# A change to a kernel

A Trainium2 kernel in raw Bass. Each change is traced through the code before it is run; then its result is given, and at the end why.

## The inputs

From the reference program:

~~~python
D_MODEL = 1024
BATCH = 1
SEQ = 256
DEPTH = 1
SSM_WIDTH = D_MODEL // 2
SSM_GROUP = 16
SSM_GROUPS = SSM_WIDTH // SSM_GROUP
SSM_STATE = 64
DT_MIN = 1e-3
DT_MAX = 1e-1
ATTN_HEADS = 8
HEAD_DIM = 64
ATTN_WIDTH = ATTN_HEADS * HEAD_DIM
MOBA_BLOCK = 256
MOBA_TOPK = 3
Q_CHUNK = 64
ROPE_THETA = 500000.0
ROT_DIM = HEAD_DIM // 4
IN_WIDTH = SSM_WIDTH + 3 * ATTN_WIDTH + 2 * D_MODEL
N_EXPERTS = 32
TOP_K = 4
D_FF = D_MODEL
SWIGLU_LIMIT = 7.0
SWIGLU_ALPHA = 1.702
EXPERT_ROWS = 256
RMS_EPS = 1e-5
kernel_name = 'hybrid_s5_moba_moe_block'
_drawn_inputs = setup_inputs
def setup_inputs(seed: int = 0) -> dict:
    key = jax.random.key(seed)
    ks = jax.random.split(key, 32)
    f32 = jnp.float32
    L, D, G, P, C = DEPTH, D_MODEL, SSM_GROUPS, SSM_STATE, SSM_GROUP
    def nrm(k, shape, scale):
        return jax.random.normal(k, shape, f32) * scale
    u01 = jax.random.uniform(ks[8], (L, G), f32)
    return {
        'x': nrm(ks[0], (BATCH, SEQ, D), 1.0),
        'c': nrm(ks[1], (BATCH, D), 1.0),
        'w_ada': nrm(ks[2], (L, D, 6 * D), D ** -0.5),
        'b_ada': nrm(ks[3], (L, 6 * D), 0.01),
        'g_mix': 1.0 + nrm(ks[4], (L, D), 0.01),
        'w_in': nrm(ks[5], (L, D, IN_WIDTH), D ** -0.5),
        'ssm_a_re': -0.5 + nrm(ks[6], (L, G, P), 0.01),
        'ssm_a_im': math.pi * jnp.arange(P, dtype=f32) + nrm(ks[7], (L, G, P), 0.01),
        'ssm_log_dt': math.log(DT_MIN) + u01 * (math.log(DT_MAX) - math.log(DT_MIN)),
        'ssm_b_re': nrm(ks[9], (L, G, P, C), (2 * C) ** -0.5),
        'ssm_b_im': nrm(ks[10], (L, G, P, C), (2 * C) ** -0.5),
        'ssm_c_re': nrm(ks[11], (L, G, C, P), (2 * P) ** -0.5),
        'ssm_c_im': nrm(ks[12], (L, G, C, P), (2 * P) ** -0.5),
        'ssm_d': nrm(ks[13], (L, SSM_WIDTH), 1.0),
        'w_glu': nrm(ks[14], (L, SSM_WIDTH, 2 * D), SSM_WIDTH ** -0.5),
        'w_attn_o': nrm(ks[15], (L, ATTN_WIDTH, D), ATTN_WIDTH ** -0.5),
        'w_out': nrm(ks[16], (L, D, D), D ** -0.5),
        'g_ffn': 1.0 + nrm(ks[17], (L, D), 0.01),
        'w_router': nrm(ks[18], (L, D, N_EXPERTS), D ** -0.5),
        'b_router': nrm(ks[19], (L, N_EXPERTS), 0.01),
        'w_gu': nrm(ks[20], (L, N_EXPERTS, D, 2 * D_FF), D ** -0.5),
        'b_gu': nrm(ks[21], (L, N_EXPERTS, 2 * D_FF), 0.01),
        'w_down': nrm(ks[22], (L, N_EXPERTS, D_FF, D), D_FF ** -0.5),
        'b_down': nrm(ks[23], (L, N_EXPERTS, D), 0.01),
        'g_final': 1.0 + nrm(ks[24], (D,), 0.01),
    }
def setup_inputs(seed=0):
    import zlib
    import numpy as np
    out = dict(_drawn_inputs(seed))
    spreads = {}
    factors = {'g_mix': 6.193,
     'ssm_a_re': 64.0,
     'ssm_log_dt': 20.947,
     'ssm_b_re': 22.472,
     'ssm_b_im': 32.195,
     'ssm_c_re': 25.152,
     'ssm_c_im': 22.018,
     'b_gu': 40.565,
     'b_down': 56.534,
     'g_final': 33.396,
     'ssm_a_im': 5.989,
     'g_ffn': 6.719,
     'b_router': 6.316}
    for name, (base, spread) in spreads.items():
        noise = np.random.default_rng([zlib.crc32(name.encode()), seed]).standard_normal(out[name].shape)
        drawn = base * np.exp(spread * noise) if base else spread * noise
        out[name] = jnp.asarray(drawn.astype(out[name].dtype))
    for name, factor in factors.items():
        out[name] = (out[name] * factor).astype(out[name].dtype)
    return out
~~~

## The kernel

This version passes the check below. Parts that the changes do not touch are left out, as marked.

~~~python
from contextlib import ExitStack
import numpy as np
import concourse.bass as bass
from concourse import mybir
F32 = mybir.dt.float32
I32 = mybir.dt.int32
ALU = mybir.AluOpType
ACT = mybir.ActivationFunctionType
AX = mybir.AxisListType
P = 128
D = 1024
T = 256
TT = T // P
KD = D // P
W = D // 2
KW = W // P
HEADS, HD = 8, 64
G, N, C = 32, 64, 16
ST = G * N // P
EXPERTS, TOPK = 32, 4
CAP = 64
OVER = 15
ITEMS = EXPERTS + OVER
COLS = ITEMS + 1
SLOTS = 12
SLOT = 2048
EPS = 1e-5
LIMIT, ALPHA = 7.0, 1.702
THETA = 500000.0
HALF = HD // 8
TWO_PI = 2.0 * np.pi
ROUND = 1.5 * 2.0 ** 23
C_TRI, C_SLOT, C_TRI32, C_ID32, C_Q, C_E, C_MB, C_SL = 0, 128, 192, 224, 256, 272, 273, 275
C_COS, C_SIN, C_CAUSAL = 280, 312, 344
C_ALL = 472
C_BIAS = 280
BF16 = mybir.dt.bfloat16
R_C, R_GMIX, R_D, R_ADA, R_WIDE, R_GFFN, R_ALL = 0, 8, 16, 20, 36, 68, 76
RUN = 4
H_COLS, H_SSM, H_ALL = P, P + R_ALL, 2 * P
SH1, SC1, GT1, SH2, SC2, GT2 = (8 * j for j in range(6))
def constants():
    c = np.zeros((P, C_ALL), np.float32)
    p = np.arange(P)
    inv = (1.0 / THETA ** (np.arange(0, 2 * HALF, 2, dtype=np.float32) / (2 * HALF))).astype(np.float32)
    ang = (np.arange(TT, dtype=np.float32)[None, :, None] * P + p.astype(np.float32)[:, None, None]) * inv[np.arange(2 * HALF) % HALF]
    c[:, C_COS:C_COS + 2 * HALF * TT] = np.cos(ang).reshape(P, -1)
    c[:, C_SIN:C_SIN + 2 * HALF * TT] = (np.sin(ang) * np.repeat([-1.0, 1.0], HALF)).reshape(P, -1)
    c[:, C_TRI:C_TRI + P] = p[:, None] < p[None, :]
    past = np.where(p[None, :] <= p[:, None], 0.0, -1e30)
    c[:, C_CAUSAL:C_CAUSAL + P] = past
    c[:, C_SLOT:C_SLOT + CAP] = np.arange(1, CAP + 1)
    e = np.arange(EXPERTS)
    c[:EXPERTS, C_TRI32:C_TRI32 + EXPERTS] = e[:, None] <= e[None, :]
    c[:, C_ID32:C_ID32 + EXPERTS] = (p % EXPERTS)[:, None] == e[None, :]
    c[:, C_SL] = p % CAP + 1
    c[:, C_Q:C_Q + OVER + 1] = np.arange(OVER + 1)
    c[:EXPERTS, C_E] = e
    c[:, C_MB:C_MB + 2] = (p // N)[:, None] == np.arange(2)
    return c
def head_layout(c, g_mix, ssm_d, b_ada, g_ffn, a_re, a_im, log_dt):
    head = np.zeros((P, H_ALL), np.float32)
    head[:, 0:P] = np.eye(P)
    cols = head[:, H_COLS:H_COLS + R_ALL]
    for at, v in ((R_C, c[0]), (R_GMIX, g_mix[0]), (R_D, ssm_d[0]), (R_ADA, b_ada[0, 0:2 * D])):
        cols[:, at:at + v.shape[0] // P] = v.reshape(-1, P).T
    wide = np.concatenate([b_ada[0, 2 * D:6 * D], g_ffn[0]]).reshape(-1, P, RUN)
    cols[:, R_WIDE:R_ALL] = wide.transpose(1, 0, 2).reshape(P, -1)
    for j, v in enumerate((a_re[0], a_im[0], np.repeat(log_dt[0], N))):
        head[:, H_SSM + ST * j:H_SSM + ST * j + ST] = v.reshape(ST, P).T
    return head
def first_layout(w_ada):
    w = w_ada[0, :, 0:2 * D].reshape(KD // 2, 2, P, 2, 2, RUN, P)
    return np.ascontiguousarray(w.transpose(4, 0, 2, 1, 5, 3, 6).reshape(KD, P, SLOT))
def b_layout(b_re, b_im):
    return np.concatenate([b[0].reshape(ST, 2, N, C).transpose(1, 2, 0, 3).reshape(P, ST * C) for b in (b_re, b_im)], axis=1)
def c_layout(c_re, c_im):
    out = np.zeros((2, N, 2, KW, 4, 2, C), np.float32)
    for r, w in enumerate((c_re, c_im)):
        w = w[0].reshape(KW, 4, 2, C, N)
        for q in range(2):
            out[q, :, r, :, :, q, :] = w[:, :, q].transpose(3, 0, 1, 2)
    return out.reshape(P, 2 * KW * P)
def build(nc, x, w_ada, w_in, w_glu, w_attn_o, w_out, w_router, b_router, w_gu, b_gu, w_down, b_down, g_final,
          const, head_in, first_in, b_laid, c_laid, out):
    ctx = ExitStack()
    def sb(name, shape, dt=F32):
        return ctx.enter_context(nc.sbuf_tensor(name, shape, dt))
    def sem(name):
        return ctx.enter_context(nc.semaphore(name))
# ... lines 91 to 93 left out
    hT = sb("hT", [P, KD, T])
    cst = sb("cst", [P, C_BIAS + D])
    ones = sb("ones", [P, P])
    mod = sb("mod", [P, 6 * KD])
    scale1 = sb("scale1", [P, KD])
    scale2 = sb("scale2", [P, KD])
    cond = sb("cond", [P, KD])
    condb = sb("condb", [P, KD, 32])
    stat = sb("stat", [P, 4, TT])
    head = sb("head", [P, H_ALL])
    ident, cols = head[:, 0:P], head[:, H_COLS:H_COLS + R_ALL]
# ... lines 105 to 118 left out
    BT = cut(2 * KW * P).rearrange("p (r m n) -> p r m n", r=2, m=KW)
    CT = cut(2 * KW * P).rearrange("p (r m n) -> p r m n", r=2, m=KW)
# ... lines 121 to 123 left out
    gbT = cut(KD * T).rearrange("p (m t) -> p m t", m=KD)
    z = cut(4 * 512).rearrange("p (b r n) -> p b r n", b=2, r=2)
    gates = z.rearrange("p b r n -> p (b r n)")
    gate_mix, gate_ffn = gates[:, 0:D], gates[:, D:D + D // 2]
    tmp = sb("tmp", [P, 2, 512])
    ptmp = sb("ptmp", [P, 512])
    first_row = [gbT.rearrange("p m t -> p (m t)")[:, 1536 + 256 * half:1792 + 256 * half] for half in range(2)]
    gluT = ecos.rearrange("p s t -> p (s t)")[:, 0:KW * T].rearrange("p (m t) -> p m t", m=KW)
    yaT = ecos.rearrange("p s t -> p (s t)")[:, 1024:3072].rearrange("p (m t) -> p m t", m=KD)
    sigb = ecos.rearrange("p s t -> p (s t)")[:, 3072:4096].rearrange("p (m t) -> p m t", m=KW)
# ... lines 134 to 138 left out
    mx = sb("mx", [P, 2, 8])
    identb, maskb = (condb[:, :, :].rearrange("p k n -> p (k n)").bitcast(BF16)[:, P * j:P * j + P] for j in range(2))
    def xT_bank(k):
        return ps[:, (2, 2, 3, 3, 4, 4, 7, 7)[k], (k % 2) * T:(k % 2) * T + T]
    def x2T_bank(i, k):
        b, n = ((0, k) if k < 4 else (1, k - 4)) if i == 0 else ((4, k) if k < 4 else (1 - k // 6, k % 2))
        return ps[:, b, P * n:P * n + P]
    def wide_order(ap):
        return ap.rearrange("p (a n b) -> p a b n", b=RUN, n=P)
    def down_pair(ap, g):
        return ap.rearrange("p (n q) -> p q n", q=4)[:, 2 * g:2 * g + 2, :]
    def rows_of(ap):
        return ap.rearrange("p (q n) -> p q n", q=2)
    def odd_last(ap):
        return ap.rearrange("p (m b) -> p b m", b=RUN)
# ... lines 154 to 162 left out
    def state(j):
        return sprm[:, j, :] if j < 5 else work[:, j - 5, :]
# ... lines 165 to 200 left out
    ps = ctx.enter_context(nc.psum_tensor("ps", [P, 8, 512], F32))
# ... lines 202 to 205 left out
    w_used = sem("w_used")
# ... lines 207 to 209 left out
    names = """x_in const_in head_in late_in gfin_in out_stored ones_set cond_set sprm_sb Bblk_set
# ... lines 211 to 215 left out
        act_set y_sb pw_up pw_sb pwT_set actT_up actT_sb comb_up comb_add sq3 fin_out
        curve_set angle_set pick_half hg_half up_c gate_s xh_set xr_set xm_set rstd_set
        x_split scale1_set turn turned row_max sqsum2 lnD lnA lnP
        cond_half ada_used Bsum_set mask_set phase_hi scale2_set hgl_up hgl_sb sums_set""".split()
    S = {n: sem(n) for n in names}
    def linker(eng, s):
        count = [0]
        def link(ins):
            count[0] += 1
            ins.then_inc(s, 1)
            eng.wait_ge(s, count[0])
        return link
    def square(eng, link, n, own):
        a, b = ecos[:, own, n // 2:n // 2 + 1], esin[:, own, n // 2:n // 2 + 1]
        c1, s1 = ecos[:, own, n + 1:n + 2], esin[:, own, n + 1:n + 2]
        link(eng.tensor_tensor(c1, a, a, ALU.mult))
        link(eng.tensor_tensor(s1, b, b, ALU.mult))
        link(eng.tensor_tensor(ecos[:, own, n:n + 1], c1, s1, ALU.subtract))
        link(eng.tensor_tensor(c1, a, b, ALU.mult))
        link(eng.tensor_tensor(esin[:, own, n:n + 1], c1, c1, ALU.add))
    def double(eng, link, n, own, scratch):
        w = min(ST // 2, 512 // n)
        for s in range(own.start, own.stop, w):
            shape = [P, w, n - 1]
            cn, sn = (e[:, s:s + w, n:n + 1].to_broadcast(shape) for e in (ecos, esin))
            ct, st = ecos[:, s:s + w, 1:n], esin[:, s:s + w, 1:n]
            t0, t1 = (scratch[r][:, 0:w * (n - 1)].rearrange("p (s t) -> p s t", s=w) for r in range(2))
            link(eng.tensor_tensor(t0, ct, cn, ALU.mult))
            link(eng.tensor_tensor(t1, st, sn, ALU.mult))
            link(eng.tensor_tensor(ecos[:, s:s + w, n + 1:2 * n], t0, t1, ALU.subtract))
            link(eng.tensor_tensor(t0, ct, sn, ALU.mult))
            link(eng.tensor_tensor(t1, st, cn, ALU.mult))
            link(eng.tensor_tensor(esin[:, s:s + w, n + 1:2 * n], t0, t1, ALU.add))
    LOW, HIGH = slice(0, ST // 2), slice(ST // 2, ST)
    def first_phase(eng, link, own):
        link(eng.memset(ecos[:, own, 0:1], 1.0))
        link(eng.memset(esin[:, own, 0:1], 0.0))
        link(eng.tensor_copy(ecos[:, own, 1:2], sprm[:, 1, own].unsqueeze(2)))
        link(eng.tensor_copy(esin[:, own, 1:2], sprm[:, 2, own].unsqueeze(2)))
    def kp(w):
        return w.rearrange("(k p) n -> p k n", p=P)
    ada, win, glu, wao, wo = kp(w_ada[0]), kp(w_in[0]), kp(w_glu[0]), kp(w_attn_o[0]), kp(w_out[0])
    def several(kind, *numbers):
        return [(kind, n) for n in numbers]
    order = several("first", 0, 1, 2, 3) + several("in", 0, 2) + several("first", 4, 5, 6, 7) + several("in", 1, *range(3, 15))
    order += several("ada", 0, 1, 2) + several("in", 15) + several("ada", 3, 4, 5) + several("ao", 0, 1) + several("ada", 6, 7)
    order += several("glu", 0, 1) + several("ada", 8, 9, 10) + several("glu", 2, 3) + several("ada", *range(11, 16)) + several("out", 0, 1, 2, 3)
    place = {o: n for n, o in enumerate(order)}
    PRE = len(order)
    use_order = several("first", 0, 1, 2, 3) + several("in", 0) + several("first", 4, 5, 6, 7) + several("in", 2, 1, *range(3, 16))
    use_order += several("ao", 0, 1) + several("glu", 0, 1, 2, 3) + several("out", 0, 1, 2, 3)
    done = {o: n + 1 for n, o in enumerate(use_order)}
    USED = len(use_order)
    def source(kind, n):
        if kind == "first":
            return first_in[n].rearrange("p (k n) -> p k n", k=2)
        if kind == "ada":
            return ada[:, n % KD:n % KD + 1, 2 * D * (1 + n // KD):2 * D * (2 + n // KD)]
        if kind == "in":
            return win[:, 4 * (n % 2):4 * (n % 2) + 4, W * (n // 2):W * (n // 2) + W]
        if kind == "ao":
            return wao[:, :, W * n:W * n + W]
        if kind == "glu":
            j = (0, 2, 1, 3)[n]
            return glu[:, :, W * j:W * j + W]
        return wo[:, 2 * n:2 * n + 2, :]
    PROJ_BANK = (0, 2, 0, 2, 0, 0, 0, 4)
    TURN_BANK = (2, 0)
    MOD_BANK = {1: 6, 2: 2}
    LAST_BANK = (6, 0)
    GU_PIECES, DN_PIECES = 4, 2
    PASS = GU_PIECES + DN_PIECES
    FINE, AHEAD, HALF_AHEAD, COARSE = 5, 6, 10, 28
    FINE_GU = 16 * 4
    WARM = (12, 5, 5, 2)
    EARLY = 4
# ... lines 292 to 303 left out
    def slot(n, k):
        return held(n).rearrange("p (k n) -> p k n", k=k)
    with nc.Block() as block:
        @block.sync
        def _(sp):
# ... lines 309 to 317 left out
            def load_piece(n):
                kind, number = order[n]
                src = source(kind, number)
                wait_free(n)
                sp.dma_start(slot(n, src.shape[1]), src).then_inc(arrived[n % SLOTS], 16)
# ... lines 323 to 333 left out
            def gu_row(e, par, j, b, s):
                k = 2 * (j % 2) + b
                sp.dma_start(gu_slot(par, j)[:, b:b + 1, :], gu_rows(e)[:, j // 2, k:k + 1]).then_inc(s, 16)
            def dn_two(e, j, b, s):
                sp.dma_start(dn_slot(j)[:, 2 * b:2 * b + 2, :], dn_rows(e)[:, j, 2 * b:2 * b + 2]).then_inc(s, 16)
            def half_gu(e, j, b):
                gu_row(e, e, j, b, gu_in[GU_PIECES * e + j])
            def half_dn(j, b):
                dn_two(0, j, b, dn_in[j])
            for n in range(place["in", 3] + 1):
                load_piece(n)
            sp.dma_start(cst[:, 0:C_ALL], const[:, :]).then_inc(S["const_in"], 16)
            sp.dma_start(b_in.rearrange("p r s c -> p (r s c)"), b_laid[:, :]).then_inc(S["const_in"], 16)
            sp.dma_start(CT.rearrange("p r m n -> p (r m n)"), c_laid[:, :]).then_inc(S["const_in"], 16)
            for n in range(place["in", 3] + 1, place["glu", 0]):
                load_piece(n)
            sp.wait_ge(S["sc_up"], HEADS // 2)
            half_gu(0, 0, 0)
# ... lines 352 to 442 left out
        def _(pe):
            mm = nc.tensor.matmul
            def take(kind, number):
                n = place[kind, number]
                pe.wait_ge(arrived[n % SLOTS], 16 * (n // SLOTS + 1))
                return n
            def warm(n):
                for _ in range(n):
                    mm(ps[:, 7, 0:P], ident, ident, start=True, stop=True, skip_group_check=True)
            pe.wait_ge(S["head_in"], 16)
            warm(WARM[0])
            pe.wait_ge(S["cond_set"], 1)
            def first_products(a):
                half = a // 4
                w = slot(take("first", a), 2 * RUN)
                for kk in range(2):
                    k = 2 * (a % 4) + kk
                    for j in range(RUN):
                        last = mm(ps[32 * j:32 * j + 32, 5 + half, 0:2 * P], condb[:, k, :], w[:, RUN * kk + j, :],
                                  start=(k == 0), stop=(k == KD - 1), skip_group_check=True)
                last.then_inc(w_used, 1)
            def first_columns(half):
                pe.wait_ge(S["modrow_sb"], half + 1)
                for cb in range(2):
                    last = nc.tensor.transpose(ps[:, 5 + half, P * cb:P * cb + P], first_row[half][:, P * cb:P * cb + P], ident)
                last.then_inc(S["modT_up"], 1)
            def x_columns(ks):
                for k in ks:
                    for i in range(TT):
                        last = nc.tensor.transpose(xT_bank(k)[:, P * i:P * i + P], xn_tok[:, i, P * k:P * k + P], ident)
                if ks[-1] % 4 == 3:
                    last.then_inc(S["xT_up"], 1)
            for a in range(3):
                first_products(a)
                if a < 2:
                    warm(WARM[1 + a])
            pe.wait_ge(S["xn1"], TT)
            x_columns(range(4))
            first_products(3)
            x_columns(range(4, 6))
            first_columns(0)
            x_columns(range(6, KD))
            def proj(g, h, part=(0, 1, 2, 3), ms=(0, 1, 2, 3)):
                n = take("in", 2 * g + h)
                w = slot(n, 4)
                b = PROJ_BANK[g]
                if h == 0 and part[0] == 0:
                    if g == 1:
                        pe.wait_ge(S["hD_sb"], 2)
                        pe.wait_ge(S["hA_sb"], 2)
                    elif 1 < g < 4:
                        pe.wait_ge(S["proj_sb"], g - 1)
                        if g == 3:
                            pe.wait_ge(S["turned_sb"], 1)
                    elif g == 4:
                        pe.wait_ge(S["turned_sb"], 2)
                    elif 4 < g < 7:
                        pe.wait_ge(S["proj_sb"], g)
                    elif g == 7:
                        pe.wait_ge(S["scanned"], 8 * KW)
                for kk in part:
                    k = 4 * h + kk
                    if g == 0:
                        pe.wait_ge(S["hA_sb" if k % 4 > 1 else "hD_sb"], 2 * h + k % 2 + 1)
                    if 1 <= g <= 3:
                        for i in range(ms[0] // 2, ms[-1] // 2 + 1):
                            last = mm(ps[:, b + i, :], hT[:, k, P * i:P * i + P], w[:, kk, :], start=(k == 0), stop=(k == KD - 1))
                    else:
                        for m in ms:
                            last = mm(ps[:, b + m // 2, (m % 2) * T:(m % 2) * T + T], w[:, kk, P * m:P * m + P], hT[:, k, :],
                                      start=(k == 0 and m % 2 == 0), stop=(k == KD - 1), skip_group_check=True)
                if part[-1] == 3 and ms[-1] == 3:
                    last.then_inc(w_used, 1)
# ... lines 516 to 539 left out
                                  xs[:, s // 2, r, T * (s % 2):T * (s % 2) + T], start=(r == 0), stop=(r == 1), skip_group_check=True)
                last.then_inc(S["xs_read"], 1)
            def b_columns():
                pe.wait_ge(S["mod1_sb"], 2)
                for r in range(2):
                    pe.wait_ge(S["Bblk_set"], 2 * r + 2)
                    for m in range(KW):
                        last = nc.tensor.transpose(ps[:, 6 + r, P * m:P * m + P],
                                                   Bblk[:, r, 4 * m:4 * m + 4].rearrange("p s q c -> p (s q c)"), ident)
                last.then_inc(S["BT_up"], 1)
            def turned_columns(n):
                pe.wait_ge(S["proj_sb"], 2 + n)
                pe.wait_ge(S["rotated"], n + 1)
                for m in range(KW):
                    for i in range(TT):
                        c0 = (m % 2) * T + P * i
                        last = nc.tensor.transpose(ps[:, TURN_BANK[n] + m // 2, c0:c0 + P], (q_tok, k_tok)[n][:, i, P * m:P * m + P], ident)
                last.then_inc(S["turned_up"], 1)
            HEAD_BANK = (2, 3)
# ... lines 559 to 587 left out
                        last = mm(ps[a:a + HD, 7, P * i:T], v_tok[:, i, HD * n:HD * n + HD], probT[:, h, T * i:T + P * i],
                                  start=(i == 0), stop=(i == 1), skip_group_check=True)
                last.then_inc(S["o_up"], 1)
            proj(0, 0)
            first_products(4)
            for kk in range(3):
                proj(1, 0, (kk,))
                first_products(5 + kk)
            proj(1, 0, (3,), (0, 1))
            first_columns(1)
            proj(1, 0, (3,), (2, 3))
            proj(0, 1)
            proj(1, 1)
            proj(2, 0)
            b_columns()
            turned_columns(0)
# ... lines 604 to 629 left out
                              start=True, stop=True, skip_group_check=True)
                last.then_inc(S["row_up"], 1)
            def modulation_columns(n):
                pe.wait_ge(S["modrow_sb"], 2 + n)
                for cb in range(4):
                    last = nc.tensor.transpose(ps[:, MOD_BANK[n], P * cb:P * cb + P], modrow.rearrange("p (n b) -> p b n", b=RUN)[:, cb, :], ident)
                last.then_inc(S["modT_up"], 1)
# ... lines 637 to 946 left out
        def _(act):
# ... lines 948 to 960 left out
                link(nc.scalar.activation(hT[:, 4 * i:4 * i + 4, :].rearrange("p k t -> p (k t)"), x_tok[:, i, :], ACT.Square,
                                          accum_out=stat[:, 0, i:i + 1]))
            nc.scalar.activation(stat[:, 1, :], stat[:, 0, :], ACT.Sqrt, bias=stat[:, 3, 0:1], scale=1.0 / D).then_inc(S["sq1"], 1)
            def first_row_copy(half):
                act.wait_ge(w_used, done["first", 4 * half + 3])
                nc.scalar.copy(first_row[half], ps[:, 5 + half, 0:T]).then_inc(S["modrow_sb"], 1)
            def first_hidden(half):
                act.wait_ge(S["mod1_sb"], half + 1)
                act.wait_ge(S["scale1_set"], half + 1)
                act.wait_ge(S["xT_up"], half + 1)
                for k in (4 * half + 2, 4 * half + 3):
                    nc.scalar.activation(hT[:, k, :], xT_bank(k), ACT.Identity,
                                         bias=mod[:, SH1 + k:SH1 + k + 1], scale=scale1[:, k:k + 1]).then_inc(S["hA_sb"], 1)
            first_row_copy(0)
            first_hidden(0)
            first_row_copy(1)
            first_hidden(1)
            def projected(g, dst):
                b = PROJ_BANK[g]
                act.wait_ge(w_used, done["in", 2 * g + 1])
                nc.scalar.copy(dst, ps[:, b:b + 2, :].rearrange("p b (m t) -> p (b m) t", t=dst.shape[2])).then_inc(S["proj_sb"], 1)
            def turned(n):
                act.wait_ge(S["turned_up"], n + 1)
                b = TURN_BANK[n]
                nc.scalar.copy((qT, kT)[n], ps[:, b:b + 2, :].rearrange("p b (m t) -> p (b m) t", t=T)).then_inc(S["turned_sb"], 1)
# ... lines 986 to 1034 left out
            def row_copy(n):
                act.wait_ge(S["row_up"], (1, 3)[n - 1])
                if n == 2:
                    act.wait_ge(S["modT_up"], 3)
                nc.scalar.copy(modrow, ps[:, MOD_BANK[n], :]).then_inc(S["modrow_sb"], 1)
            def sigmoid_b(h):
                act.wait_ge(w_used, done["glu", 2 * h + 1])
                if h == 1:
                    act.wait_ge(S["ya_set"], 1)
                b = 6 - 4 * h
                nc.scalar.activation(sigb, ps[:, b:b + 2, :].rearrange("p b (m t) -> p (b m) t", t=T), ACT.Sigmoid).then_inc(S["sigb_set"], 1)
# ... lines 1046 to 1141 left out
            nc.gpsimd.tensor_copy(identb, ident).then_inc(S["mask_set"], 1)
            nc.gpsimd.tensor_copy(maskb, cst[:, C_CAUSAL:C_CAUSAL + P]).then_inc(S["mask_set"], 1)
# ... lines 1144 to 1160 left out
        def _(dve):
            link = linker(dve, S["lnD"])
            V = nc.vector
# ... lines 1164 to 1172 left out
            def mod_group(ap, n):
                return ap[:, 2 * KD * n:2 * KD * (n + 1)].rearrange("p (j c) -> p c j", j=4)
            def modT(bank):
                return ps[:, bank, :].rearrange("p (c j r) -> p c j r", c=4, j=4)[:, :, :, 0]
            def first_part(ap, half):
                return ap[:, 0:2 * KD].rearrange("p (s h j) -> p s h j", s=2, h=2)[:, :, half, :]
            def firstT(half):
                return ps[:, 5 + half, 0:T].rearrange("p (s j r) -> p s j r", s=2, j=4)[:, :, :, 0]
            dve.wait_ge(S["curve_set"], 1)
            V.tensor_tensor(state(5), are, state(13), ALU.mult).then_inc(S["angle_set"], 1)
            link(V.tensor_tensor(state(6), aim, state(13), ALU.mult))
# ... lines 1184 to 1200 left out
            def normalized():
                dve.wait_ge(S["sq1"], 1)
                link(V.reciprocal(stat[:, 2, :], stat[:, 1, :]))
                for i in range(TT):
                    V.tensor_scalar(xn_tok[:, i, :], x_tok[:, i, :], stat[:, 2, i:i + 1], None, ALU.mult).then_inc(S["xn1"], 1)
            def coefficients():
                link(V.tensor_tensor(state(8), state(0), state(1), ALU.mult))
                link(V.tensor_tensor(state(9), state(0), state(2), ALU.mult))
                link(V.tensor_scalar(state(8), state(8), -1.0, None, ALU.add))
                link(V.tensor_tensor(state(11), state(8), are, ALU.mult))
                link(V.tensor_tensor(state(12), state(9), aim, ALU.mult))
                link(V.tensor_tensor(state(11), state(11), state(12), ALU.add))
                link(V.tensor_tensor(state(3), state(11), state(10), ALU.mult))
                link(V.tensor_tensor(state(11), state(9), are, ALU.mult))
                link(V.tensor_tensor(state(12), state(8), aim, ALU.mult))
                link(V.tensor_tensor(state(11), state(11), state(12), ALU.subtract))
                link(V.tensor_tensor(state(4), state(11), state(10), ALU.mult))
            def first_modulation(half):
                dve.wait_ge(S["modT_up"], half + 1)
                V.tensor_tensor(first_part(mod, half), firstT(half), first_part(cols[:, R_ADA:R_ADA + 2 * KD], half),
                                ALU.add).then_inc(S["mod1_sb"], 1)
                dve.wait_ge(S["mod1_sb"], half + 1)
                k4 = slice(4 * half, 4 * half + 4)
                V.scalar_tensor_tensor(scale1[:, k4], mod[:, SC1 + 4 * half:SC1 + 4 * half + 4], 1.0,
                                       cols[:, R_GMIX + 4 * half:R_GMIX + 4 * half + 4], ALU.add, ALU.mult).then_inc(S["scale1_set"], 1)
                dve.wait_ge(S["scale1_set"], half + 1)
                dve.wait_ge(S["xT_up"], half + 1)
                for k in (4 * half, 4 * half + 1):
                    V.tensor_scalar(hT[:, k, :], xT_bank(k), scale1[:, k:k + 1],
                                    mod[:, SH1 + k:SH1 + k + 1], ALU.mult, ALU.add).then_inc(S["hD_sb"], 1)
            def level(n):
                square(V, link, n, LOW)
                double(V, link, n, LOW, (tmp[:, 0], tmp[:, 1]) if n < T // 2 else (ptmp, probs))
            first_phase(V, link, LOW)
            level(2)
            normalized()
            level(4)
            square(V, link, 8, LOW)
            first_modulation(0)
            double(V, link, 8, LOW, (tmp[:, 0], tmp[:, 1]))
            level(16)
            level(32)
            coefficients()
            square(V, link, T // 4, LOW)
            first_modulation(1)
            double(V, link, T // 4, LOW, (tmp[:, 0], tmp[:, 1]))
            dve.wait_ge(S["const_in"], 48)
            cr = sprm[:, 3, :].unsqueeze(2).to_broadcast([P, ST, C])
            ci = sprm[:, 4, :].unsqueeze(2).to_broadcast([P, ST, C])
# ... lines 1250 to 1253 left out
                V.tensor_tensor(b_sum(r), t0, t1, ALU.subtract if r == 0 else ALU.add).then_inc(S["Bsum_set"], 1)
                dve.wait_ge(S["Bsum_set"], r + 1)
            def rotary(n):
                heads = (q_tok, k_tok)[n].rearrange("p i (h d) -> p i h d", d=HD)[:, :, :, 0:2 * HALF]
                t = tmp[:, 0, 0:TT * HEADS * 2 * HALF].rearrange("p (i h e) -> p i h e", i=TT, h=HEADS)
                cos, sin = (cst[:, c:c + 2 * HALF * TT].rearrange("p (i e) -> p i e", i=TT).unsqueeze(2).to_broadcast([P, TT, HEADS, 2 * HALF])
                            for c in (C_COS, C_SIN))
                lower, upper = slice(0, HALF), slice(HALF, 2 * HALF)
                dve.wait_ge(S["proj_sb"], 2 + n)
                link(V.tensor_tensor(t[:, :, :, lower], heads[:, :, :, upper], sin[:, :, :, lower], ALU.mult))
                link(V.tensor_tensor(t[:, :, :, upper], heads[:, :, :, lower], sin[:, :, :, upper], ALU.mult))
                link(V.tensor_tensor(heads, heads, cos, ALU.mult))
                V.tensor_tensor(heads, heads, t, ALU.add).then_inc(S["rotated"], 1)
                dve.wait_ge(S["rotated"], n + 1)
            square(V, link, T // 2, LOW)
            double(V, link, T // 2, slice(0, ST // 4), (ptmp, probs))
            dve.wait_ge(S["Bblk_set"], 4)
            rotary(0)
# ... lines 1272 to 1312 left out
                V.scalar_tensor_tensor(uT[:, m, :], uT[:, m, :], cols[:, R_D + m:R_D + m + 1],
                                       ps[:, 6, (m % 2) * T:(m % 2) * T + T], ALU.mult, ALU.add).then_inc(S["y_skip"], 1)
            def modulation(n):
                dve.wait_ge(S["modT_up"], n + 2)
                V.tensor_tensor(mod_group(mod, n), modT(MOD_BANK[n]), mod_group(cols[:, R_ADA:R_ADA + 6 * KD], n),
                                ALU.add).then_inc(S["mod2_sb"], 1)
                dve.wait_ge(S["mod2_sb"], n)
                if n == 2:
                    V.scalar_tensor_tensor(scale2[:, :], mod[:, SC2:SC2 + KD], 1.0, cols[:, R_GFFN:R_GFFN + KD], ALU.add, ALU.mult).then_inc(S["scale2_set"], 1)
                    dve.wait_ge(S["scale2_set"], 1)
# ... lines 1323 to 1571 left out
_INS = ["x", "w_ada", "w_in", "w_glu", "w_attn_o", "w_out", "w_router", "b_router", "w_gu", "b_gu", "w_down", "b_down", "g_final"]
def kernel(**inputs):
# ... lines 1574 to 1576 left out
    arrays = {f"in_{n}": np.ascontiguousarray(inputs[n]) for n in _INS}
    arrays["in_const"] = constants()
    arrays["in_head"] = head_layout(*(np.asarray(inputs[n]) for n in ("c", "g_mix", "ssm_d", "b_ada", "g_ffn", "ssm_a_re", "ssm_a_im", "ssm_log_dt")))
    arrays["in_first"] = first_layout(np.asarray(inputs["w_ada"]))
    arrays["in_b"] = b_layout(*(np.asarray(inputs[n]) for n in ("ssm_b_re", "ssm_b_im")))
    arrays["in_c"] = c_layout(*(np.asarray(inputs[n]) for n in ("ssm_c_re", "ssm_c_im")))
    args = [nc.dram_tensor(n, a.shape, F32, kind="ExternalInput").ap() for n, a in arrays.items()]
    out = nc.dram_tensor("out_0", (1, T, D), F32, kind="ExternalOutput").ap()
# ... lines 1585 to 1588 left out
~~~

## The check

Each version is built for the chip and then run in the instruction-level simulator with its race detector on. The run must end, and the outputs must be finite and agree with the reference within bounds. A version can fail by a data race, a semaphore race, a deadlock, NaN or inf, wrong values, a read of memory that it has not written, or a refusal by the build. The simulator fills memory that was never written with NaN and refuses most reads of bytes that still belong to an earlier tile. The race detector takes semaphore waits and drains, with what follows from them, as order. Queue order serves between TensorE's matmuls and transposes, except in the row-tile case below; on another engine it does not order a compute instruction's write after an earlier compute instruction's read, whatever the distance. It also counts as data races, when nothing orders them, two engines on one PSUM bank and 32-partition quadrant, reads included; two matmuls from different row tiles of one tiling mode into one bank and quadrant; and two Pool instructions in which different Q7 cores both read or both write the same 16 partitions, the cores being counted from each operand's start partition. A wait on an engine's compute instruction covers its earlier compute instructions. Most reads of SBUF or PSUM bytes last written under another tensor's name are refused, padding included.

## Change 1, to the kernel above

~~~diff
--- before.py
+++ after.py
@@ -70,8 +70,11 @@
         head[:, H_SSM + ST * j:H_SSM + ST * j + ST] = v.reshape(ST, P).T
     return head
 def first_layout(w_ada):
-    w = w_ada[0, :, 0:2 * D].reshape(KD // 2, 2, P, 2, 2, RUN, P)
-    return np.ascontiguousarray(w.transpose(4, 0, 2, 1, 5, 3, 6).reshape(KD, P, SLOT))
+    w = w_ada[0, :, 0:2 * D].reshape(2, 4, P, 2, 4, T)
+    return np.ascontiguousarray(w.transpose(4, 0, 2, 1, 3, 5).reshape(KD, P, SLOT))
+def pair_layout(w_in):
+    w = w_in[0, :, 0:2 * W].reshape(4, 2, P, 2 * W)
+    return np.ascontiguousarray(w.transpose(0, 2, 1, 3).reshape(4, P, SLOT))
 def b_layout(b_re, b_im):
     return np.concatenate([b[0].reshape(ST, 2, N, C).transpose(1, 2, 0, 3).reshape(P, ST * C) for b in (b_re, b_im)], axis=1)
 def c_layout(c_re, c_im):
@@ -82,7 +85,7 @@
             out[q, :, r, :, :, q, :] = w[:, :, q].transpose(3, 0, 1, 2)
     return out.reshape(P, 2 * KW * P)
 def build(nc, x, w_ada, w_in, w_glu, w_attn_o, w_out, w_router, b_router, w_gu, b_gu, w_down, b_down, g_final,
-          const, head_in, first_in, b_laid, c_laid, out):
+          const, head_in, first_in, pair_in, b_laid, c_laid, out):
     ctx = ExitStack()
     def sb(name, shape, dt=F32):
         return ctx.enter_context(nc.sbuf_tensor(name, shape, dt))
@@ -127,7 +130,7 @@
     gate_mix, gate_ffn = gates[:, 0:D], gates[:, D:D + D // 2]
     tmp = sb("tmp", [P, 2, 512])
     ptmp = sb("ptmp", [P, 512])
-    first_row = [gbT.rearrange("p m t -> p (m t)")[:, 1536 + 256 * half:1792 + 256 * half] for half in range(2)]
+    first_row = [gbT.rearrange("p m t -> p (m t)")[:, 1536 + P * quarter:1536 + P * quarter + P] for quarter in range(4)]
     gluT = ecos.rearrange("p s t -> p (s t)")[:, 0:KW * T].rearrange("p (m t) -> p m t", m=KW)
     yaT = ecos.rearrange("p s t -> p (s t)")[:, 1024:3072].rearrange("p (m t) -> p m t", m=KD)
     sigb = ecos.rearrange("p s t -> p (s t)")[:, 3072:4096].rearrange("p (m t) -> p m t", m=KW)
@@ -139,7 +142,7 @@
     mx = sb("mx", [P, 2, 8])
     identb, maskb = (condb[:, :, :].rearrange("p k n -> p (k n)").bitcast(BF16)[:, P * j:P * j + P] for j in range(2))
     def xT_bank(k):
-        return ps[:, (2, 2, 3, 3, 4, 4, 7, 7)[k], (k % 2) * T:(k % 2) * T + T]
+        return ps[:, (4, 7)[k // 2 % 2], (k % 2) * T:(k % 2) * T + T]
     def x2T_bank(i, k):
         b, n = ((0, k) if k < 4 else (1, k - 4)) if i == 0 else ((4, k) if k < 4 else (1 - k // 6, k % 2))
         return ps[:, b, P * n:P * n + P]
@@ -216,7 +219,7 @@
         act_set y_sb pw_up pw_sb pwT_set actT_up actT_sb comb_up comb_add sq3 fin_out
         curve_set angle_set pick_half hg_half up_c gate_s xh_set xr_set xm_set rstd_set
         x_split scale1_set turn turned row_max sqsum2 lnD lnA lnP
-        cond_half ada_used Bsum_set mask_set phase_hi scale2_set hgl_up hgl_sb sums_set""".split()
+        cond_half u_up ada_used Bsum_set mask_set phase_hi scale2_set hgl_up hgl_sb sums_set""".split()
     S = {n: sem(n) for n in names}
     def linker(eng, s):
         count = [0]
@@ -257,18 +260,21 @@
     ada, win, glu, wao, wo = kp(w_ada[0]), kp(w_in[0]), kp(w_glu[0]), kp(w_attn_o[0]), kp(w_out[0])
     def several(kind, *numbers):
         return [(kind, n) for n in numbers]
-    order = several("first", 0, 1, 2, 3) + several("in", 0, 2) + several("first", 4, 5, 6, 7) + several("in", 1, *range(3, 15))
+    order = [("uq" if j == 2 else "first", q if j == 2 else 2 * q + j) for q in range(4) for j in (0, 1, 2)] + several("in", *range(4, 15))
     order += several("ada", 0, 1, 2) + several("in", 15) + several("ada", 3, 4, 5) + several("ao", 0, 1) + several("ada", 6, 7)
     order += several("glu", 0, 1) + several("ada", 8, 9, 10) + several("glu", 2, 3) + several("ada", *range(11, 16)) + several("out", 0, 1, 2, 3)
     place = {o: n for n, o in enumerate(order)}
     PRE = len(order)
-    use_order = several("first", 0, 1, 2, 3) + several("in", 0) + several("first", 4, 5, 6, 7) + several("in", 2, 1, *range(3, 16))
+    use_order = several("first", 0, 1, 2, 3) + several("uq", 0) + several("first", 4, 5) + several("uq", 1) + several("first", 6, 7)
+    use_order += several("uq", 2, 3) + several("in", *range(4, 16))
     use_order += several("ao", 0, 1) + several("glu", 0, 1, 2, 3) + several("out", 0, 1, 2, 3)
     done = {o: n + 1 for n, o in enumerate(use_order)}
     USED = len(use_order)
     def source(kind, n):
         if kind == "first":
-            return first_in[n].rearrange("p (k n) -> p k n", k=2)
+            return first_in[n].rearrange("p (k n) -> p k n", k=4)
+        if kind == "uq":
+            return pair_in[n].rearrange("p (k n) -> p k n", k=2)
         if kind == "ada":
             return ada[:, n % KD:n % KD + 1, 2 * D * (1 + n // KD):2 * D * (2 + n // KD)]
         if kind == "in":
@@ -340,12 +346,12 @@
                 gu_row(e, e, j, b, gu_in[GU_PIECES * e + j])
             def half_dn(j, b):
                 dn_two(0, j, b, dn_in[j])
-            for n in range(place["in", 3] + 1):
+            for n in range(place["uq", 3] + 1):
                 load_piece(n)
             sp.dma_start(cst[:, 0:C_ALL], const[:, :]).then_inc(S["const_in"], 16)
             sp.dma_start(b_in.rearrange("p r s c -> p (r s c)"), b_laid[:, :]).then_inc(S["const_in"], 16)
             sp.dma_start(CT.rearrange("p r m n -> p (r m n)"), c_laid[:, :]).then_inc(S["const_in"], 16)
-            for n in range(place["in", 3] + 1, place["glu", 0]):
+            for n in range(place["uq", 3] + 1, place["glu", 0]):
                 load_piece(n)
             sp.wait_ge(S["sc_up"], HEADS // 2)
             half_gu(0, 0, 0)
@@ -453,44 +459,55 @@
             warm(WARM[0])
             pe.wait_ge(S["cond_set"], 1)
             def first_products(a):
-                half = a // 4
-                w = slot(take("first", a), 2 * RUN)
-                for kk in range(2):
-                    k = 2 * (a % 4) + kk
-                    for j in range(RUN):
-                        last = mm(ps[32 * j:32 * j + 32, 5 + half, 0:2 * P], condb[:, k, :], w[:, RUN * kk + j, :],
+                quarter, k4 = a // 2, a % 2
+                if quarter > 1 and k4 == 0:
+                    pe.wait_ge(S["mod1_sb"], quarter - 1)
+                w = slot(take("first", a), 4)
+                for kk in range(4):
+                    k = 4 * k4 + kk
+                    for j in range(4):
+                        last = mm(ps[32 * j:32 * j + 32, 5 + quarter % 2, 0:P], condb[:, k, :], w[:, kk, P * j:P * j + P],
                                   start=(k == 0), stop=(k == KD - 1), skip_group_check=True)
                 last.then_inc(w_used, 1)
-            def first_columns(half):
-                pe.wait_ge(S["modrow_sb"], half + 1)
-                for cb in range(2):
-                    last = nc.tensor.transpose(ps[:, 5 + half, P * cb:P * cb + P], first_row[half][:, P * cb:P * cb + P], ident)
-                last.then_inc(S["modT_up"], 1)
-            def x_columns(ks):
-                for k in ks:
+            def first_columns(quarter):
+                pe.wait_ge(S["modrow_sb"], quarter + 1)
+                nc.tensor.transpose(ps[:, 5 + quarter % 2, 0:P], first_row[quarter], ident).then_inc(S["modT_up"], 1)
+            def x_columns(quarter):
+                if quarter == 0:
+                    pe.wait_ge(S["xn1"], TT)
+                elif quarter > 1:
+                    pe.wait_ge(S["hD_sb"], quarter - 1)
+                    pe.wait_ge(S["hA_sb"], quarter - 1)
+                for k in (2 * quarter, 2 * quarter + 1):
                     for i in range(TT):
                         last = nc.tensor.transpose(xT_bank(k)[:, P * i:P * i + P], xn_tok[:, i, P * k:P * k + P], ident)
-                if ks[-1] % 4 == 3:
-                    last.then_inc(S["xT_up"], 1)
-            for a in range(3):
-                first_products(a)
-                if a < 2:
-                    warm(WARM[1 + a])
-            pe.wait_ge(S["xn1"], TT)
-            x_columns(range(4))
-            first_products(3)
-            x_columns(range(4, 6))
+                last.then_inc(S["xT_up"], 1)
+            def pair(g, k):
+                w = slot(take("uq", k // 2), 2)
+                pe.wait_ge(S["hA_sb" if k % 2 else "hD_sb"], k // 2 + 1)
+                b = PROJ_BANK[g]
+                if g == 0:
+                    for m in range(4):
+                        last = mm(ps[:, b + m // 2, (m % 2) * T:(m % 2) * T + T], w[:, k % 2, P * m:P * m + P], hT[:, k, :],
+                                  start=(k == 0 and m % 2 == 0), stop=(k == KD - 1), skip_group_check=True)
+                    if k == KD - 1:
+                        last.then_inc(S["u_up"], 1)
+                else:
+                    for i in range(TT):
+                        last = mm(ps[:, b + i, :], hT[:, k, P * i:P * i + P], w[:, k % 2, W:2 * W], start=(k == 0), stop=(k == KD - 1))
+                    if k % 2 == 1:
+                        last.then_inc(w_used, 1)
+            first_products(0)
+            warm(WARM[1])
+            first_products(1)
+            x_columns(0)
             first_columns(0)
-            x_columns(range(6, KD))
             def proj(g, h, part=(0, 1, 2, 3), ms=(0, 1, 2, 3)):
                 n = take("in", 2 * g + h)
                 w = slot(n, 4)
                 b = PROJ_BANK[g]
                 if h == 0 and part[0] == 0:
-                    if g == 1:
-                        pe.wait_ge(S["hD_sb"], 2)
-                        pe.wait_ge(S["hA_sb"], 2)
-                    elif 1 < g < 4:
+                    if g < 4:
                         pe.wait_ge(S["proj_sb"], g - 1)
                         if g == 3:
                             pe.wait_ge(S["turned_sb"], 1)
@@ -502,9 +519,7 @@
                         pe.wait_ge(S["scanned"], 8 * KW)
                 for kk in part:
                     k = 4 * h + kk
-                    if g == 0:
-                        pe.wait_ge(S["hA_sb" if k % 4 > 1 else "hD_sb"], 2 * h + k % 2 + 1)
-                    if 1 <= g <= 3:
+                    if g <= 3:
                         for i in range(ms[0] // 2, ms[-1] // 2 + 1):
                             last = mm(ps[:, b + i, :], hT[:, k, P * i:P * i + P], w[:, kk, :], start=(k == 0), stop=(k == KD - 1))
                     else:
@@ -540,7 +555,7 @@
                                   xs[:, s // 2, r, T * (s % 2):T * (s % 2) + T], start=(r == 0), stop=(r == 1), skip_group_check=True)
                 last.then_inc(S["xs_read"], 1)
             def b_columns():
-                pe.wait_ge(S["mod1_sb"], 2)
+                pe.wait_ge(S["mod1_sb"], 4)
                 for r in range(2):
                     pe.wait_ge(S["Bblk_set"], 2 * r + 2)
                     for m in range(KW):
@@ -588,16 +603,17 @@
                         last = mm(ps[a:a + HD, 7, P * i:T], v_tok[:, i, HD * n:HD * n + HD], probT[:, h, T * i:T + P * i],
                                   start=(i == 0), stop=(i == 1), skip_group_check=True)
                 last.then_inc(S["o_up"], 1)
-            proj(0, 0)
-            first_products(4)
-            for kk in range(3):
-                proj(1, 0, (kk,))
-                first_products(5 + kk)
-            proj(1, 0, (3,), (0, 1))
-            first_columns(1)
-            proj(1, 0, (3,), (2, 3))
-            proj(0, 1)
-            proj(1, 1)
+            for q in range(3):
+                pair(0, 2 * q)
+                pair(1, 2 * q)
+                first_products(2 * q + 2)
+                first_products(2 * q + 3)
+                x_columns(q + 1)
+                pair(0, 2 * q + 1)
+                first_columns(q + 1)
+                pair(1, 2 * q + 1)
+            pair(0, 6), pair(0, 7)
+            pair(1, 6), pair(1, 7)
             proj(2, 0)
             b_columns()
             turned_columns(0)
@@ -630,7 +646,7 @@
                               start=True, stop=True, skip_group_check=True)
                 last.then_inc(S["row_up"], 1)
             def modulation_columns(n):
-                pe.wait_ge(S["modrow_sb"], 2 + n)
+                pe.wait_ge(S["modrow_sb"], 4 + n)
                 for cb in range(4):
                     last = nc.tensor.transpose(ps[:, MOD_BANK[n], P * cb:P * cb + P], modrow.rearrange("p (n b) -> p b n", b=RUN)[:, cb, :], ident)
                 last.then_inc(S["modT_up"], 1)
@@ -961,23 +977,25 @@
                 link(nc.scalar.activation(hT[:, 4 * i:4 * i + 4, :].rearrange("p k t -> p (k t)"), x_tok[:, i, :], ACT.Square,
                                           accum_out=stat[:, 0, i:i + 1]))
             nc.scalar.activation(stat[:, 1, :], stat[:, 0, :], ACT.Sqrt, bias=stat[:, 3, 0:1], scale=1.0 / D).then_inc(S["sq1"], 1)
-            def first_row_copy(half):
-                act.wait_ge(w_used, done["first", 4 * half + 3])
-                nc.scalar.copy(first_row[half], ps[:, 5 + half, 0:T]).then_inc(S["modrow_sb"], 1)
-            def first_hidden(half):
-                act.wait_ge(S["mod1_sb"], half + 1)
-                act.wait_ge(S["scale1_set"], half + 1)
-                act.wait_ge(S["xT_up"], half + 1)
-                for k in (4 * half + 2, 4 * half + 3):
-                    nc.scalar.activation(hT[:, k, :], xT_bank(k), ACT.Identity,
-                                         bias=mod[:, SH1 + k:SH1 + k + 1], scale=scale1[:, k:k + 1]).then_inc(S["hA_sb"], 1)
-            first_row_copy(0)
-            first_hidden(0)
-            first_row_copy(1)
-            first_hidden(1)
+            def first_row_copy(quarter):
+                act.wait_ge(w_used, done["first", 2 * quarter + 1])
+                nc.scalar.copy(first_row[quarter], ps[:, 5 + quarter % 2, 0:P]).then_inc(S["modrow_sb"], 1)
+            def first_hidden(quarter):
+                act.wait_ge(S["mod1_sb"], quarter + 1)
+                act.wait_ge(S["scale1_set"], quarter + 1)
+                act.wait_ge(S["xT_up"], quarter + 1)
+                k = 2 * quarter + 1
+                nc.scalar.activation(hT[:, k, :], xT_bank(k), ACT.Identity,
+                                     bias=mod[:, SH1 + k:SH1 + k + 1], scale=scale1[:, k:k + 1]).then_inc(S["hA_sb"], 1)
+            for quarter in range(4):
+                first_row_copy(quarter)
+                first_hidden(quarter)
             def projected(g, dst):
                 b = PROJ_BANK[g]
-                act.wait_ge(w_used, done["in", 2 * g + 1])
+                if g == 0:
+                    act.wait_ge(S["u_up"], 1)
+                else:
+                    act.wait_ge(w_used, done["uq", 3] if g == 1 else done["in", 2 * g + 1])
                 nc.scalar.copy(dst, ps[:, b:b + 2, :].rearrange("p b (m t) -> p (b m) t", t=dst.shape[2])).then_inc(S["proj_sb"], 1)
             def turned(n):
                 act.wait_ge(S["turned_up"], n + 1)
@@ -1035,7 +1053,7 @@
             def row_copy(n):
                 act.wait_ge(S["row_up"], (1, 3)[n - 1])
                 if n == 2:
-                    act.wait_ge(S["modT_up"], 3)
+                    act.wait_ge(S["modT_up"], 5)
                 nc.scalar.copy(modrow, ps[:, MOD_BANK[n], :]).then_inc(S["modrow_sb"], 1)
             def sigmoid_b(h):
                 act.wait_ge(w_used, done["glu", 2 * h + 1])
@@ -1174,10 +1192,10 @@
                 return ap[:, 2 * KD * n:2 * KD * (n + 1)].rearrange("p (j c) -> p c j", j=4)
             def modT(bank):
                 return ps[:, bank, :].rearrange("p (c j r) -> p c j r", c=4, j=4)[:, :, :, 0]
-            def first_part(ap, half):
-                return ap[:, 0:2 * KD].rearrange("p (s h j) -> p s h j", s=2, h=2)[:, :, half, :]
-            def firstT(half):
-                return ps[:, 5 + half, 0:T].rearrange("p (s j r) -> p s j r", s=2, j=4)[:, :, :, 0]
+            def first_part(ap, quarter):
+                return ap[:, 0:2 * KD].rearrange("p (s q j) -> p s q j", s=2, q=4)[:, :, quarter, :]
+            def firstT(quarter):
+                return ps[:, 5 + quarter % 2, 0:P].rearrange("p (s j r) -> p s j r", s=2, j=2)[:, :, :, 0]
             dve.wait_ge(S["curve_set"], 1)
             V.tensor_tensor(state(5), are, state(13), ALU.mult).then_inc(S["angle_set"], 1)
             link(V.tensor_tensor(state(6), aim, state(13), ALU.mult))
@@ -1215,35 +1233,38 @@
                 link(V.tensor_tensor(state(12), state(8), aim, ALU.mult))
                 link(V.tensor_tensor(state(11), state(11), state(12), ALU.subtract))
                 link(V.tensor_tensor(state(4), state(11), state(10), ALU.mult))
-            def first_modulation(half):
-                dve.wait_ge(S["modT_up"], half + 1)
-                V.tensor_tensor(first_part(mod, half), firstT(half), first_part(cols[:, R_ADA:R_ADA + 2 * KD], half),
+            def first_modulation(quarter):
+                dve.wait_ge(S["modT_up"], quarter + 1)
+                V.tensor_tensor(first_part(mod, quarter), firstT(quarter), first_part(cols[:, R_ADA:R_ADA + 2 * KD], quarter),
                                 ALU.add).then_inc(S["mod1_sb"], 1)
-                dve.wait_ge(S["mod1_sb"], half + 1)
-                k4 = slice(4 * half, 4 * half + 4)
-                V.scalar_tensor_tensor(scale1[:, k4], mod[:, SC1 + 4 * half:SC1 + 4 * half + 4], 1.0,
-                                       cols[:, R_GMIX + 4 * half:R_GMIX + 4 * half + 4], ALU.add, ALU.mult).then_inc(S["scale1_set"], 1)
-                dve.wait_ge(S["scale1_set"], half + 1)
-                dve.wait_ge(S["xT_up"], half + 1)
-                for k in (4 * half, 4 * half + 1):
-                    V.tensor_scalar(hT[:, k, :], xT_bank(k), scale1[:, k:k + 1],
-                                    mod[:, SH1 + k:SH1 + k + 1], ALU.mult, ALU.add).then_inc(S["hD_sb"], 1)
+                dve.wait_ge(S["mod1_sb"], quarter + 1)
+                k = 2 * quarter
+                V.scalar_tensor_tensor(scale1[:, k:k + 2], mod[:, SC1 + k:SC1 + k + 2], 1.0,
+                                       cols[:, R_GMIX + k:R_GMIX + k + 2], ALU.add, ALU.mult).then_inc(S["scale1_set"], 1)
+                dve.wait_ge(S["scale1_set"], quarter + 1)
+                dve.wait_ge(S["xT_up"], quarter + 1)
+                V.tensor_scalar(hT[:, k, :], xT_bank(k), scale1[:, k:k + 1],
+                                mod[:, SH1 + k:SH1 + k + 1], ALU.mult, ALU.add).then_inc(S["hD_sb"], 1)
             def level(n):
                 square(V, link, n, LOW)
                 double(V, link, n, LOW, (tmp[:, 0], tmp[:, 1]) if n < T // 2 else (ptmp, probs))
+            scratch = (tmp[:, 0], tmp[:, 1])
             first_phase(V, link, LOW)
             level(2)
             normalized()
             level(4)
-            square(V, link, 8, LOW)
             first_modulation(0)
-            double(V, link, 8, LOW, (tmp[:, 0], tmp[:, 1]))
-            level(16)
+            coefficients()
+            level(8)
+            square(V, link, 16, LOW)
+            first_modulation(1)
+            double(V, link, 16, LOW, scratch)
             level(32)
-            coefficients()
             square(V, link, T // 4, LOW)
-            first_modulation(1)
-            double(V, link, T // 4, LOW, (tmp[:, 0], tmp[:, 1]))
+            first_modulation(2)
+            double(V, link, T // 4, LOW, scratch)
+            square(V, link, T // 2, LOW)
+            first_modulation(3)
             dve.wait_ge(S["const_in"], 48)
             cr = sprm[:, 3, :].unsqueeze(2).to_broadcast([P, ST, C])
             ci = sprm[:, 4, :].unsqueeze(2).to_broadcast([P, ST, C])
@@ -1265,7 +1286,6 @@
                 link(V.tensor_tensor(heads, heads, cos, ALU.mult))
                 V.tensor_tensor(heads, heads, t, ALU.add).then_inc(S["rotated"], 1)
                 dve.wait_ge(S["rotated"], n + 1)
-            square(V, link, T // 2, LOW)
             double(V, link, T // 2, slice(0, ST // 4), (ptmp, probs))
             dve.wait_ge(S["Bblk_set"], 4)
             rotary(0)
@@ -1313,7 +1333,7 @@
                 V.scalar_tensor_tensor(uT[:, m, :], uT[:, m, :], cols[:, R_D + m:R_D + m + 1],
                                        ps[:, 6, (m % 2) * T:(m % 2) * T + T], ALU.mult, ALU.add).then_inc(S["y_skip"], 1)
             def modulation(n):
-                dve.wait_ge(S["modT_up"], n + 2)
+                dve.wait_ge(S["modT_up"], n + 4)
                 V.tensor_tensor(mod_group(mod, n), modT(MOD_BANK[n]), mod_group(cols[:, R_ADA:R_ADA + 6 * KD], n),
                                 ALU.add).then_inc(S["mod2_sb"], 1)
                 dve.wait_ge(S["mod2_sb"], n)
@@ -1578,6 +1598,7 @@
     arrays["in_const"] = constants()
     arrays["in_head"] = head_layout(*(np.asarray(inputs[n]) for n in ("c", "g_mix", "ssm_d", "b_ada", "g_ffn", "ssm_a_re", "ssm_a_im", "ssm_log_dt")))
     arrays["in_first"] = first_layout(np.asarray(inputs["w_ada"]))
+    arrays["in_pair"] = pair_layout(np.asarray(inputs["w_in"]))
     arrays["in_b"] = b_layout(*(np.asarray(inputs[n]) for n in ("ssm_b_re", "ssm_b_im")))
     arrays["in_c"] = c_layout(*(np.asarray(inputs[n]) for n in ("ssm_c_re", "ssm_c_im")))
     args = [nc.dram_tensor(n, a.shape, F32, kind="ExternalInput").ap() for n, a in arrays.items()]
~~~

### Trace

1. The hunks, in order.
- `first_layout` is recut into 8 pieces, index 2*quarter+k4. The new `pair_layout` gives 4 pieces of w_in columns 0..1023, fed through `pair_in`.
- `first_row` becomes four 128-wide views of gbT, columns 1536..2047.
- `xT_bank` moves from banks 2,3,4,7 to banks 4,7.
- Semaphore `u_up` is new. `order`, `use_order` and `source` gain kind "uq". The sync loops use place["uq", 3].
- PE: `first_products`, `first_columns` and `x_columns` go by quarter, and the new `pair` replaces proj for g 0 and 1. `b_columns` waits mod1_sb 4, and `modulation_columns` waits modrow_sb 4+n.
- ACT: `first_row_copy` and `first_hidden` go by quarter. `projected` and `row_copy` have new thresholds.
- DVE: `first_part`, `firstT` and `first_modulation` go by quarter. `coefficients` and the levels are reordered, and `modulation` waits n+4.
- Host: the array `in_pair` is added.

2. Layouts. The reshape (2,4,P,2,4,T) holds (k4, kk, p, s, quarter, 256), and transpose(4,0,2,1,3,5) gives quarter, k4, p, kk, s, 256. Piece a is therefore [P, 4, 512] = 2048 = SLOT. `w[:, kk, P*j:P*j+P]` with j=0..3 is s=j//2, block j%2. After the transpose, column 32j is shift block 0,1 and then scale block 0,1. `firstT` with s=2, j=2, r=32 reads columns 0,32,64,96. `first_part` addresses 8s+2q+j; for quarter 3 that is 6,7,14,15, which matches SH1=0 and SC1=8. `pair_layout` gives 2 x 1024 per partition; the u part is 0:512 and the g=1 part `W:2 * W`. The argument order const, head, first, pair, b, c matches the dict. Values hold here.

3. w_used numbering. PE issues first 0,1, then q=0: pair(0,0), pair(1,0), first 2,3, pair(0,1), pair(1,1), which increments for uq0. The sequence is first 0-3, uq0, first 4,5, uq1, first 6,7, uq2, uq3. `use_order` says the same: done first 1 = 2, first 3 = 4, first 5 = 7, first 7 = 10, uq3 = 12. `pair` with g=0 adds nothing to w_used, and g=1 adds at odd k. The numbering agrees. `order` loads first 0, first 1, uq 0 and so on, 12 pieces for 12 slots, so the first loads need no reuse.

4. Can PE deadlock? For q=0, pair(0,0) needs hD_sb 1. That needs xT_up 1, given by x_columns(0), and mod1_sb 1, given by modT_up 1 from first_columns(0). Both are issued earlier. pair(0,1) needs hA_sb 1 from first_hidden(0), which depends on the same events. first_columns(1) needs modrow_sb 2 after first 3, issued before it. For q=2, first_products(6) waits mod1_sb 2, which follows first_columns(1) from q=0 and x_columns(1). x_columns(3) waits hD_sb 2 and hA_sb 2, already produced for quarter 1. No cycle appears.

5. Banks 5 and 6. Quarter 2 rewrites bank 5 after `pe.wait_ge(S["mod1_sb"], quarter - 1)`, value 1, which is the DVE read of firstT(0). ACT's row copy came before that through modrow_sb 1 and modT_up 1. Quarter 3 on bank 6 waits value 2. The row blocks 32j are column tiles with full K=128, so no row-tile conflict arises. `b_columns` on bank 6 waits mod1_sb 4. These close.

6. PE against the readers of banks 4 and 7. Quarter 2 writes bank 4 again after hD_sb 1 and hA_sb 1, the two reads of quarter 0. Quarter 3 writes bank 7 after value 2. Warm-up matmuls touch bank 7 on the same engine before x_columns(1). b_columns uses bank 7 after pair(0,6) and pair(0,7) waited hD_sb 4 and hA_sb 4. These close.

7. Do DVE and ACT meet in one bank? The new line is `return ps[:, (4, 7)[k // 2 % 2], (k % 2) * T:(k % 2) * T + T]`. For quarter 0, k=0 gives bank 4, columns 0:256, and k=1 gives bank 4, columns 256:512. Quarter 1 puts k=2 and 3 both in bank 7. Quarter 3 puts k=6 and 7 in bank 7.
DVE runs `V.tensor_scalar(hT[:, k, :], xT_bank(k), ...)` with `k = 2 * quarter`, so it reads bank 4 at quarter 0. ACT runs `nc.scalar.activation(hT[:, k, :], xT_bank(k), ...)` with `k = 2 * quarter + 1`, also bank 4. Both read all 128 partitions, hence the same four quadrants.

8. Is anything ordering that pair? DVE waits modT_up, mod1_sb, scale1_set and xT_up, all at quarter+1, and then reads. ACT waits mod1_sb, scale1_set and xT_up at the same values, and then reads. ACT never waits hD_sb here, and DVE never waits hA_sb. The common events release both at once: scale1_set quarter+1 is DVE's previous instruction, so the two reads start nearly together. In the old kernel DVE took k 0,1 (bank 2) and ACT k 2,3 (bank 3), then 4,5 (bank 4) against 6,7 (bank 7), so the banks were apart. The split by parity loses that. The Trainium skill's PSUM page says that ScalarE reading with VectorE reading one bank and quadrant collides even on disjoint columns, and the check counts it as a race.

9. Other places, briefly. `projected(0)` waits u_up 1, set at pair(0,7), which completes banks 0,1. proj(2) on bank 0 waits proj_sb 1. modT_up counts 4 first transposes, so `modulation` n=1 waiting 5 and row_copy's 5 agree. `coefficients` moves earlier; who fills state(10) and state(0) is partly in left-out lines, so that stays open. scratch tmp is used only by DVE in the printed level calls.

10. Weighing. Layouts, counts and PE waits come out right. The bank 4 and bank 7 reads by ScalarE and VectorE have no order between them in any of the four quarters, on every schedule, and occur early, before any output could be compared. The forecast is a PSUM bank conflict reported as a data race between the activation in `first_hidden` and the tensor_scalar in `first_modulation`.

Verdict before the run: it fails with a data race (chance of passing: 4 in 100).

### Result

The version failed with a data race.

~~~text
PsumBankConflict: PSUM bank conflict (core 0): DVE READ(ps) and the earlier Activation READ(ps) both use PSUM bank 4, partitions 0-31, and nothing orders them: the earlier instruction is Activation instruction #11 and engine DVE is only synchronized with Activation instructions through #10.
Prior Instruction I-3451 : ACT Activation wait:S[xT_up]>=1 out=[dt.float32@hT_set+256:[[2048, 128], [1, 256]]] in=[dt.float32@ps_set+2304:[[4096, 128], [1, 256]], dt.float32@mod_set+1:[[48, 128], [1, 1]], dt.float32@scale1_set+1:[[8, 128], [1, 1]], 0] func=ActivationFunctionType.Identity  update:S[hA_sb]++1
Current Instruction I-4122 : DVE TensorScalarPtr wait:S[xT_up]>=1 out=[dt.float32@hT_set:[[2048, 128], [1, 256]]] in=[dt.float32@ps_set+2048:[[4096, 128], [1, 256]], dt.float32@scale1_set:[[8, 128], [1, 1]], dt.float32@mod_set:[[48, 128], [1, 1]]] op0=AluOpType.mult reverse0=False op1=AluOpType.add reverse1=False apply_transpose=False is_tensor_scalar_addr=False is_scalar_tensor_tensor=False is_tensor_tensor_scan=False negate_second_output=False  update:S[hD_sb]++1
~~~

## Why change 1 failed

Another version passed the same check. Against the failing version:

~~~diff
--- before.py
+++ after.py
@@ -142,7 +142,7 @@
     mx = sb("mx", [P, 2, 8])
     identb, maskb = (condb[:, :, :].rearrange("p k n -> p (k n)").bitcast(BF16)[:, P * j:P * j + P] for j in range(2))
     def xT_bank(k):
-        return ps[:, (4, 7)[k // 2 % 2], (k % 2) * T:(k % 2) * T + T]
+        return ps[:, (4, 7)[k % 2], 0:T]
     def x2T_bank(i, k):
         b, n = ((0, k) if k < 4 else (1, k - 4)) if i == 0 else ((4, k) if k < 4 else (1 - k // 6, k % 2))
         return ps[:, b, P * n:P * n + P]
@@ -475,9 +475,9 @@
             def x_columns(quarter):
                 if quarter == 0:
                     pe.wait_ge(S["xn1"], TT)
-                elif quarter > 1:
-                    pe.wait_ge(S["hD_sb"], quarter - 1)
-                    pe.wait_ge(S["hA_sb"], quarter - 1)
+                else:
+                    pe.wait_ge(S["hD_sb"], quarter)
+                    pe.wait_ge(S["hA_sb"], quarter)
                 for k in (2 * quarter, 2 * quarter + 1):
                     for i in range(TT):
                         last = nc.tensor.transpose(xT_bank(k)[:, P * i:P * i + P], xn_tok[:, i, P * k:P * k + P], ident)
~~~

The new `xT_bank`, `ps[:, (4, 7)[k // 2 % 2], (k % 2) * T:(k % 2) * T + T]`, puts both columns of a quarter in one bank. In `first_modulation` DVE reads `xT_bank(k)` with `k = 2 * quarter`; in `first_hidden` ACT reads it with `k = 2 * quarter + 1`. For quarter 0 these are bank 4 columns 0:256 and 256:512, all partitions: I-4122 (`ps_set+2048`) and I-3451 (`ps_set+2304`). Both wait `xT_up` 1, `mod1_sb` 1 and `scale1_set` 1; neither waits for the other's `hA_sb` or `hD_sb`. DVE is synchronized with Activation only through #10, and the read is #11.

The deciding rule, that two engines on one bank and quadrant conflict, reads included, stands in the stated check and in the Trainium skill's PSUM page. The old kernel's split gave DVE bank 2 and ACT bank 3, then 4 and 7.

The repair's first hunk, `(4, 7)[k % 2], 0:T`, gives DVE bank 4 and ACT bank 7, a cure. Its second hunk follows from it: every quarter now rewrites both banks, so PE must wait for the previous quarter's reads.

A chip would be harmed if the reads overlap: the PSUM page measured ScalarE-read with VectorE-read raising the error with mostly wrong data.

The trace in hindsight. Steps 7 and 8 decided it: one bank for both k of a quarter, the two engines divided by the parity of k, and no wait between the two readers; the message names that pair at quarter 0. The result settles only this pair; the repaired version passing shows the layouts, counts and remaining waits of steps 2 to 6 and 9 sufficed in the simulator, with `xT_bank` and the `x_columns` waits changed.

Recounted: w_used values 2, 4, 7, 10, 12 hold; four first transposes precede the waits for 5 on `modT_up`. Step 9 left the early `coefficients` open because of left-out lines, without guessing.

To carry over. When a change re-splits work between ScalarE and VectorE, recompute which PSUM bank each reads on every trip; disjoint columns of one bank and quadrant still conflict unless a wait orders the two reads.
